# Conditioned trunk block: mLSTM and convolution branches, gated merge, convolutional FFN

A Trainium2 kernel in Tile, and a series of changes to it. Each change is traced through the code, then its result is given.

The kernel keeps activations as [128, 640] tiles, eight per model width, and runs a modulated norm, an mLSTM branch and a convolution branch side by side, a gated merge and a feed-forward part with a depthwise convolution. Weights arrive on the sync queue in groups of eight blocks; `prep` splits each group into a rounded half `hi` and a remainder `lo`, and `three` sums three TensorE products of halves into PSUM. Side work is written as generators, which `_Order` resumes by a modelled clock, and as `od.later` items such as convolution taps and modulation rows, which fill modelled gaps of VectorE. The pools have fixed slot counts: 38 for tag `A`, 21 for the tiles that `A2` makes, 4 for tag `ad`. Semaphores generated from the recorded accesses order the engines, and `tc.manual_schedule()` leaves the sequence of instructions to the kernel's own calls.

## The inputs

The reference program's inputs, by name, type and shape:

~~~text
x_prompt: float32 [1, 128, 1024]
x_sample: float32 [1, 512, 1024]
c: float32 [1, 1024]
state_C: float32 [1, 1, 2, 4, 128, 128]
state_n: float32 [1, 1, 2, 4, 128]
state_m: float32 [1, 1, 2, 4]
c_ctx: float32 [1024]
w_ada: float32 [1, 1024, 6144]
b_ada: float32 [1, 6144]
norm1_g: float32 [1, 1024]
w_in: float32 [1, 1024, 5136]
b_in: float32 [1, 5136]
mlstm_norm_g: float32 [1, 512]
w_proj_a: float32 [1, 512, 1024]
conv_dw_w: float32 [1, 31, 512]
conv_dw_b: float32 [1, 512]
conv_ln_g: float32 [1, 512]
conv_ln_b: float32 [1, 512]
w_proj_b: float32 [1, 512, 1024]
w_out: float32 [1, 1024, 1024]
norm2_g: float32 [1, 1024]
w_up: float32 [1, 1024, 5632]
ffn_dw_w: float32 [1, 3, 3, 2816]
ffn_dw_b: float32 [1, 2816]
w_down: float32 [1, 2816, 1024]
final_norm_g: float32 [1024]
~~~

## The kernel

This version passes the check below. Parts that the changes do not touch are left out, as marked.

~~~python
from contextlib import ExitStack
import numpy as np
import concourse.bass as bass
import concourse.tile as tile
from concourse import mybir
from concourse._compat import with_exitstack
F32 = mybir.dt.float32
F32R = mybir.dt.float32r
BF16 = mybir.dt.bfloat16
AF = mybir.ActivationFunctionType
ALU = mybir.AluOpType
P = 128
D = 1024
KD = D // P
NCTX = 128
NLAT = 512
T = NCTX + NLAT
TH = T // 2
NH = 4
NCH = T // P
CONV_W = 31
PADW = 15
TF = 656
D_FF = 2816
NF = D_FF // P
NFH = NF // 2
GRID_W = 64
ROWP = GRID_W + 1
NROW = NLAT // GRID_W
GF = NCTX + 1 + NROW * ROWP
EPS = 1e-6
QS = float(P) ** -0.5
BIG = 1e30
_COLS = {}
# ... lines 35 to 41 left out
NCOLS = _n
NSEL = 128 + 128 + 4 + 8 + 8
NMASK = 2 * 128
UPS = [list(range(0, NFH + 1)), list(range(NFH + 1, NF))]
DNS = [list(range(0, NFH)), list(range(NFH, NF))]
NPRE = 2
NA = 38
NA2 = 21
NACT2 = 10
NAD = 4
HOLE = 600.0
NB = 19
NC2 = 11
SLACK = 600.0
KQ = [("k", 0), ("k", 1), ("q", 0), ("q", 1), ("k", 2), ("k", 3), ("q", 2), ("q", 3)]
def _blocks():
    b = []
# ... lines 59 to 67 left out
    for m in range(8):
        for mm in range(NPRE) if m == 0 else (m + NPRE - 1,):
            if mm < 8:
                b += [(nm, k, mm) for nm in ("ga", "gb") for k in range(KD)]
        b += [("pa", k, m) for k in range(4)]
        b += [("pb", k, m) for k in range(4)]
# ... lines 74 to 78 left out
    for i, (fs, ks) in enumerate(zip(UPS, DNS)):
        for f in fs[2:] if i == 0 else fs:
            b += [("up", k, f) for k in range(KD)]
            b += [("up", k, NF + f) for k in range(KD)]
        for nm, npre in (("dn", 2),) if i == 0 else (("dnA", 3), ("dnB", 0)):
            b += [(nm, f, m) for m in range(npre) for f in ks[:-1]]
            b += [(nm, ks[-1], m) for m in range(npre)]
            b += [(nm, f, m) for m in range(npre, 8) for f in ks]
    return b
BLOCKS = _blocks()
GB = 8
NSTART = 2 * GB
NGRP = -(-len(BLOCKS) // GB)
class _Timed:
    def __init__(self, eng, order, key):
        self._eng, self._order, self._key = eng, order, key
    def __getattr__(self, name):
        fn = getattr(self._eng, name)
        def call(*args, **kw):
            ops = [a for a in (*args, *kw.values()) if hasattr(a, "tensor")]
            if self._key == "V":
                self._order.before(ops)
            self._order.issue(self._key, name, ops, kw)
            return fn(*args, **kw)
        return call
class _Order:
    LAT = 150.0
    def __init__(self):
        self.free = {}
        self.ready = {}
        self.side = []
        self.bg = {}
        self.line = None
        self.filling = False
    @property
    def now(self):
        return self.free.get("PE", 0.0)
    @staticmethod
    def _size(ap):
        n = 1
        for d in ap.shape[1:]:
            n *= d
        return n
    def cost(self, key, name, ops, kw):
        n = self._size(ops[0])
        if key == "PE":
            n = self._size(ops[2])
            if ops[2].tensor.dtype == F32:
                if kw.get("tile_position") is not None:
                    return n / 2.4 + 10
                return max(4 * n / 2.4, 213.0) if n >= P else 410.0
            return n / 2.4 + 3 if n >= 256 or ops[2].tensor.dtype == BF16 else 213.0
        if key == "S":
            return 95 + n / 1.2 + (93 if "accum_out" in kw else 0)
        if key == "V":
            fast = name in ("tensor_scalar", "tensor_copy", "memset")
            if name == "reciprocal":
                return 70 + 6.2 * n
            return (125 if name == "scalar_tensor_tensor" else 75) + n / (1.92 if fast else 0.96)
        if key == "G":
            return 70 + n * 1.1
        return ops[0].shape[0] * n * 4 / 360.0
    def issue(self, key, name, ops, kw):
        out, ins = ops[0], ops[1:]
        acc = kw.get("accum_out")
        t = max([self.free.get(key, 0.0)] + [self.ready.get(a.tensor.name, 0.0) for a in ins if a is not acc])
        if key == "Q":
            t = max(t, self.now)
        if key == "PE" and not kw.get("start", True):
            pass
        elif key in ("V", "S", "G"):
            t = max(t, self.ready.get(out.tensor.name, 0.0) - self.LAT)
        t += self.cost(key, name, ops, kw)
        self.free[key] = t
        done = t + (2000.0 if key == "Q" else self.LAT)
        for a in (out,) if acc is None else (out, acc):
            self.ready[a.tensor.name] = done
        if self.line is not None and key != "PE":
            self.line[0] = max(self.line[0], done)
    def before(self, ops):
        while self.bg and not self.filling:
            t = max(self.ready.get(a.tensor.name, 0.0) for a in ops[1:] or ops)
            if t < self.free.get("V", 0.0) + HOLE:
                break
            self.fill()
    def spawn(self, gen):
        t = [0.0, gen, False]
        self.side.append(t)
        self._go(t)
        return t
    def _go(self, t):
        outer, self.line = self.line, t
        t[0] = self.now
        try:
            t[0] += 1000.0 * (next(t[1]) or 0.0)
        except StopIteration:
            t[2] = True
            self.side.remove(t)
        self.line = outer
    def step(self):
        for t in list(self.side):
            if not t[2] and t[0] <= self.now:
                self._go(t)
        while self.bg and self.free.get("V", 0.0) < self.now + SLACK:
            self.fill()
    def finish(self, *tasks):
        for t in tasks:
            while not t[2]:
                first = min((s for s in self.side if s is not self.line), key=lambda s: s[0])
                self.free["PE"] = max(self.now, first[0])
                self._go(first)
                self.step()
    def later(self, tag, fn, lane=0):
        self.bg.setdefault(lane, []).append((tag, fn))
    def fill(self):
        outer, self.line = self.line, None
        self.filling = True
        lane = next(iter(self.bg))
        work = self.bg.pop(lane)
        work.pop(0)[1]()
        if work:
            self.bg[lane] = work
        self.line = outer
        self.filling = False
    def waits(self, tag):
        return any(t == tag for work in self.bg.values() for t, _ in work)
    def need(self, tag):
        while self.waits(tag):
            self.fill()
@with_exitstack
def tile_trunk(
    ctx: ExitStack,
    tc: tile.TileContext,
    xT: bass.AP,
# ... lines 213 to 224 left out
):
    nc = tc.nc
    od = _Order()
    V, S, G, PE, Q = (_Timed(e, od, k) for e, k in ((nc.vector, "V"), (nc.scalar, "S"), (nc.gpsimd, "G"),
                                                    (nc.tensor, "PE"), (nc.sync, "Q")))
    cp = ctx.enter_context(tc.tile_pool(name="cp", bufs=1))
    ap = ctx.enter_context(tc.tile_pool(name="ap", bufs=NA))
    sp = ctx.enter_context(tc.tile_pool(name="sp", bufs=3))
    wp = ctx.enter_context(tc.tile_pool(name="wp", bufs=3))
    sm = ctx.enter_context(tc.tile_pool(name="sm", bufs=2))
    pools = {}
    def psum_pools(nmm, nps):
        if pools:
            pools["stack"].close()
        pools["stack"] = st = ExitStack()
        pools["mm"] = st.enter_context(tc.tile_pool(name=f"mm{nmm}", bufs=nmm, space=bass.MemoryType.PSUM))
        pools["ps"] = st.enter_context(tc.tile_pool(name=f"ps{nps}", bufs=nps, space=bass.MemoryType.PSUM))
    psum_pools(2, 4)
    ctx.enter_context(tc.manual_schedule())
    first = ExitStack()
    adp = first.enter_context(tc.tile_pool(name="adp", bufs=6))
    def A(shape, dt=F32, name="a"):
        return ap.tile(shape, dt, tag="A", name=name)
    def small(shape, name):
        if shape[1] >= 64:
            return A(shape, name=name)
        return sm.tile(shape, F32, tag=name, name=name)
    def mm_ps():
        return pools["mm"].tile([P, 2, 512], F32, tag="mm", name="mm")
    def ps():
        return pools["ps"].tile([P, 512], F32, tag="ps", name="ps")
    def halves(t):
        return t[:, 0:T].rearrange("p (h n) -> p h n", h=2)
    HALF = [slice(0, TH), slice(TH, T)]
    cols = cp.tile([P, NCOLS], F32, name="cols")
    Q.dma_start(cols, cols_d)
    sel = cp.tile([P, NSEL], F32, name="sel")
# ... lines 262 to 264 left out
    def col(name, i=0):
        a = _COLS[name][0] + i
        return cols[:, a:a + 1]
    def colr(name):
        a, b = _COLS[name]
        return cols[:, a:b]
    bidx = {b: i for i, b in enumerate(BLOCKS)}
    stage = {}
    ready = {}
    lines = {}
    def load(g):
        if g in stage or g in ready or g >= NGRP:
            return
        t = sp.tile([P, GB * P], F32, tag="st", name="wst")
        Q.dma_start(t, w_d[g])
        stage[g] = t
    def prep(g):
        if g in ready or g >= NGRP:
            return
        load(g)
        src = stage.pop(g)
        hi = wp.tile([P, GB * P], F32R, tag="wh", name="wh")
        lo = wp.tile([P, GB * P], F32R, tag="wl", name="wl")
        def parts():
            S.activation(hi, src, AF.Copy)
            yield
            V.tensor_sub(lo, src, hi.bitcast(F32))
        ready[g] = (hi, lo)
        lines[g] = od.spawn(parts())
    state = {"g": -1}
    def W(b, width=P):
        g, o = divmod(bidx[b], GB)
        if g > state["g"]:
            state["g"] = g
            for gg in range(g, g + 3):
                prep(gg)
            for gg in range(g + 3, g + 5):
                if bidx[b] >= NSTART:
                    load(gg)
        if g in lines:
            od.finish(lines.pop(g))
        hi, lo = ready[g]
        return hi[:, o * P:o * P + width], lo[:, o * P:o * P + width]
    def three(out, whl, xhl, first, last):
        (wh, wl), (xh, xl) = whl, xhl
        for o, s in out:
            PE.matmul(o, lhsT=wh, rhs=xh[:, s], start=first, stop=False)
        for o, s in out:
            PE.matmul(o, lhsT=wh, rhs=xl[:, s], start=False, stop=False)
        for o, s in out:
            PE.matmul(o, lhsT=wl, rhs=xh[:, s], start=False, stop=last)
        od.step()
    def mtile(mat, m, ks, xs, pt=None, first=True, last=True):
        pt = mm_ps() if pt is None else pt
        outs = [(pt[:, h, 0:TH], HALF[h]) for h in range(2)]
        for i, k in enumerate(ks):
            three(outs, W((mat, k, m)), xs[i], first and i == 0, last and i == len(ks) - 1)
        return pt
    def split(src, name, hi=None, lo=None):
        hi = A([P, T], F32R, name + "h") if hi is None else hi
        lo = A([P, T], F32R, name + "l") if lo is None else lo
        S.activation(hi, src, AF.Copy)
        V.tensor_sub(lo, src, hi.bitcast(F32))
        return hi, lo
    ones32 = cp.tile([P, 32], F32, name="ones32")
    V.memset(ones32, 1.0)
    epsc = cp.tile([P, 1], F32, name="epsc")
    V.memset(epsc, EPS)
    bgrp = T // 4
    def colsum_into(pc, tile_, n, first, last):
        for g in range(4):
            PE.matmul(pc[32 * g:32 * g + 32, 0:n], lhsT=ones32, rhs=tile_[:, g * n:(g + 1) * n],
                      start=first, stop=last, tile_position=(0, 32 * g))
    def bcast(r, n):
        out = []
        for h in range(2):
            pt = ps()
            for j in range(2):
                g = 2 * h + j
                PE.matmul(pt[:, j * n:(j + 1) * n], lhsT=sel[:, 256 + g:257 + g].to_broadcast([P, P]), rhs=r,
                          start=True, stop=True)
            out.append(pt[:, 0:2 * n])
        return out
    def rstd(src, w, scale, name):
        y = small([P, w], name + "y")
        S.activation(y, src, AF.Sqrt, scale=scale, bias=epsc)
        v = small([P, w], name + "v")
        V.tensor_scalar(v, src, scale, EPS, op0=ALU.mult, op1=ALU.add)
        V.reciprocal(y, y)
        t = small([P, w], name + "t")
        V.tensor_mul(t, y, y)
        V.scalar_tensor_tensor(t, t, -0.5, v, op0=ALU.mult, op1=ALU.mult)
        V.scalar_tensor_tensor(y, t, 1.5, y, op0=ALU.add, op1=ALU.mult)
        return y
    def sqrt_table():
        t = small([P, 1], "warm")
        S.activation(t, epsc, AF.Sqrt)
# ... lines 362 to 368 left out
    def ada1_load(j):
        t = [adp.tile([P, 4, 256], F32, tag="ad1", name="adst") for _ in range(2)]
        for i in range(2):
            Q.dma_start(t[i], ada1_d[j, :, 4 * i:4 * i + 4, :])
        adst[j] = t
# ... lines 374 to 376 left out
    sc_pad = cp.tile([P, KD, 32], F32, name="sc_pad")
    V.memset(sc_pad, 0.0)
    V.tensor_scalar(sc_pad[:, :, 0:2], th.rearrange("p (k c) -> p k c", c=2), 0.5, None, op0=ALU.mult)
    mods = cp.tile([P, 48, 2], F32, name="mods")
    sc1p = cp.tile([P, 8], F32, name="sc1p")
    V.tensor_scalar(sc1p, colr("b_ada")[:, 8:16], 1.0, None, op0=ALU.add)
    halfc = cp.tile([P, 40], F32, name="halfc")
    HC = {}
# ... lines 385 to 402 left out
    def hcol(name, i):
        return halfc[:, HC[name] + i:HC[name] + i + 1]
    def modulate(src, sh, a1, j, name):
        for c, s in ((0, slice(0, NCTX)), (1, slice(NCTX, T))):
            V.tensor_scalar(src[:, s], src[:, s], a1[:, j, c:c + 1], sh[:, j, c:c + 1],
                            op0=ALU.mult, op1=ALU.add)
        return split(src, name)
    a1 = cp.tile([P, 8, 2], F32, name="a1")
    hs = []
    def ada1(j):
        st = adst.pop(j)
        pr = ps()
        for k in range(KD):
            g = k % 4
            PE.matmul(pr[32 * g:32 * g + 32, 0:256], lhsT=sc_pad[:, k, :], rhs=st[k // 4][:, k % 4, :],
                      start=(k < 4), stop=(k >= 4), tile_position=(0, 32 * g))
        mrow = small([P, 256], "mrow")
        S.activation(mrow, pr[:, 0:256], AF.Copy)
        return mrow
    def ada1_mods(j, mrow):
        pm = ps()
        for i in range(2):
            PE.matmul(pm[:, 128 * i:128 * i + 128], lhsT=mrow[:, 128 * i:128 * i + 128], rhs=adasel,
                      start=True, stop=True)
        V.tensor_scalar(mods[:, j, :], pm[:, 0:2], col("b_ada", j), None, op0=ALU.add)
        V.tensor_scalar(a1[:, j, :], pm[:, 128:130], sc1p[:, j:j + 1], col("norm1_g", j),
                        op0=ALU.add, op1=ALU.mult)
    def first_h(j):
        if j == 0:
            for h in range(2):
                V.tensor_mul(x[j][:, HALF[h]], x[j][:, HALF[h]], rb[h])
        else:
            V.tensor_mul(x[j], x[j], rbs)
        hs.append(modulate(x[j], mods, a1, j, "h"))
    def u0_k(j):
        for i, m in enumerate((0, 4, 1)):
            three([(pu[i][h], HALF[h]) for h in range(2)], W(("u", j, m)), hs[j], j == 0, j == KD - 1)
# ... lines 440 to 461 left out
    def glu_a(m, pa):
        y = A([P, T], name="gy")
        if isinstance(pa, list):
            for h in range(2):
                S.activation(y[:, HALF[h]], pa[h], AF.Identity, scale=0.5, bias=hcol("b_ua", m))
        else:
            S.activation(halves(y), pa[:, :, 0:TH], AF.Identity, scale=0.5, bias=hcol("b_ua", m))
        return y
    def glu_b(m, y, pb):
# ... lines 471 to 482 left out
        return g
    z = [None] * 4
    MID = CONV_W // 2
    def conv_tap(m, g, j):
        d = j - MID
        w = col("conv_w", m * CONV_W + j)
        if d == 0:
            z[m] = A([P, TF], name="z")
            V.tensor_scalar(z[m], g, w, col("conv_b", m), op0=ALU.mult, op1=ALU.add)
        else:
            a, b = max(0, -d), TF - max(0, d)
            V.scalar_tensor_tensor(z[m][:, a:b], g[:, a + d:b + d], w, z[m][:, a:b],
                                   op0=ALU.mult, op1=ALU.add)
    def add_conv(m, g):
        for j in [MID] + [j for j in range(CONV_W) if j != MID]:
            od.later("conv", lambda m=m, g=g, j=j: conv_tap(m, g, j), m % 2)
    y0 = glu_a(0, pu[0])
    y1 = glu_a(1, pu[2])
    add_conv(0, glu_b(0, y0, pu[1]))
    for m in range(1, 4):
        y = y1 if m == 1 else glu_a(m, mtile("u", m, range(KD), hs))
        pb = mtile("u", m + 4, range(KD), hs)
        add_conv(m, glu_b(m, y, pb))
    modp = cp.tile([P, 32, 2, 2], F32, name="modp")
    cb = []
    def ada_cond():
        for c in range(2):
            for i in range(2):
                t = A2([P, 512], name="cb")
                Q.dma_start(t, crow_d[c:c + 1, 512 * i:512 * i + 512].to_broadcast([P, 512]))
                e = A2([P, 512], name="cbt")
                S.activation(e, t, AF.Tanh, scale=0.5)
                V.scalar_tensor_tensor(t, e, 1.0, t, op0=ALU.add, op1=ALU.mult)
                V.tensor_scalar(t, t, 0.5, None, op0=ALU.mult)
                cb.append(t)
    adq = {}
    def ada_load(n):
        if n < 64:
            t, i = divmod(n, 2)
            st = adp2.tile([P, 512], F32, tag="ad", name="ad")
            Q.dma_start(st, ada2_d[t, :, 512 * i:512 * i + 512])
            adq[n] = st
    def ada_tile(n, c):
        t, i = divmod(n, 2)
        if n not in adq:
            ada_load(n)
        st = adq[n]
        junk = sm.tile([P, 512], BF16, tag="junk", name="junk", bufs=2)
        V.scalar_tensor_tensor(junk, st, 1.0, cb[2 * c + i], op0=ALU.mult, op1=ALU.mult,
                               accum_out=modp[:, t, i, c:c + 1])
        if c == 1:
            adq.pop(n)
            ada_load(n + NAD)
    def ada_done(a, b):
        V.tensor_add(mods[:, 16 + a:16 + b, :], modp[:, a:b, 0, :], modp[:, a:b, 1, :])
        V.tensor_add(mods[:, 16 + a:16 + b, :], mods[:, 16 + a:16 + b, :],
                     colr("b_ada")[:, 16 + a:16 + b].unsqueeze(2).to_broadcast([P, b - a, 2]))
    mid = ExitStack()
    mc = mid.enter_context(tc.tile_pool(name="mc", bufs=1))
    bp = mid.enter_context(tc.tile_pool(name="bp", bufs=NB))
    cp2 = mid.enter_context(tc.tile_pool(name="cp2", bufs=NC2))
    P1 = P + 1
    def B(shape, name):
        return bp.tile(shape, F32, tag="B", name=name)
    def C2(shape, name):
        return cp2.tile(shape, F32, tag="C", name=name)
    kT = []
    qT = []
    bqs = cp.tile([P, 4], F32, name="bqs")
    V.tensor_scalar(bqs, colr("b_q"), QS, None, op0=ALU.mult)
    def kq_tile(nm, m):
        pt = mtile(nm, m, range(KD), hs)
        t = A([P, T], name=nm)
        if nm == "k":
            S.activation(halves(t), pt[:, :, 0:TH], AF.Identity, bias=col("b_k", m))
            kT.append(t)
        else:
            S.activation(halves(t), pt[:, :, 0:TH], AF.Identity, scale=QS, bias=bqs[:, m:m + 1])
            qT.append(t)
    for nm, m in KQ[:4]:
        kq_tile(nm, m)
# ... lines 564 to 566 left out
    for c in range(NCH):
        t = B([P, NH, P1], "v")
        G.memset(t[:, :, P:P1], 1.0)
        va.append(t)
    pv = [mm_ps(), mm_ps()]
    pv = [pv[c // 2][:, c % 2, :] for c in range(4)] + [ps()]
    for k in range(KD):
        w = W(("v", k, 0), 512)
# ... lines 575 to 577 left out
    for c in range(NCH):
        V.tensor_tensor(va[c][:, :, 0:P], pv[c].rearrange("p (a b) -> p a b", a=NH),
                        vb.rearrange("p (a b) -> p a b", a=NH), op=ALU.add)
    pg = mtile("g", 0, range(KD), hs)
    GR = 64
    FW, BW = slice(0, 4), slice(32, 36)
    ca = mc.tile([P, NCH, P], F32, name="ca")
    ej = mc.tile([P, NCH, GR], F32, name="ej")
    decb = mc.tile([P, 8, NCH], F32, name="decb")
    ones64 = mc.tile([GR, P], F32, name="ones64")
    V.memset(ones64, 1.0)
    MR = A([P, T], F32R, name="MR")
    IR = A([P, T], F32R, name="IR")
    def gates():
        gi = A([GR, T], name="gi")
        S.activation(halves(gi), pg[0:GR, :, 0:TH], AF.Identity, bias=col("b_gi")[0:GR])
        az = A([GR, T], name="az")
        S.activation(halves(az), pg[GR:P, :, 0:TH], AF.Abs, bias=col("b_gf")[GR:P])
        lf = A([GR, T], name="lf")
        V.tensor_scalar(halves(lf), pg[GR:P, :, 0:TH], col("b_gf")[GR:P], 0.0, op0=ALU.add, op1=ALU.min)
        S.activation(az, az, AF.Exp, scale=-1.0)
        S.activation(az, az, AF.Ln, bias=1.0)
        V.tensor_sub(lf, lf, az)
# ... lines 601 to 609 left out
        M = A([GR, T], name="M")
        G.memset(M, 0.0)
        pk1 = A([P, T], name="pk1")
        yield
        V.tensor_tensor_scan(bc[FW, :], keep[FW, :], lf[FW, :], 0.0, op0=ALU.mult, op1=ALU.add)
        V.tensor_tensor_scan(bc[BW, ::-1], keep[BW, ::-1], lf[BW, ::-1], 0.0, op0=ALU.mult, op1=ALU.add)
# ... lines 616 to 646 left out
        Q.dma_start(om, me[:, 0:1])
        yield
        V.tensor_tensor(pk1[GR:P, :].rearrange("p (c l) -> p c l", l=P), arow.rearrange("p (c l) -> p c l", l=P),
                        ml[:, :].unsqueeze(2).to_broadcast([GR, NCH, P]), op=ALU.subtract)
# ... lines 651 to 653 left out
        V.tensor_tensor(inter.rearrange("p (c l) -> p c l", l=P), mp[:, :].unsqueeze(2).to_broadcast([GR, NCH, P]),
                        M3, op=ALU.subtract)
        S.activation(inter, inter, AF.Exp)
        dec = small([GR, NCH], "dec")
        V.tensor_sub(dec, mp, ml)
        S.activation(dec, dec, AF.Exp)
        for src, dst in ((M, MR), (inter, IR)):
            V.tensor_copy(dst[0:GR, :], src)
            V.tensor_sub(dst[GR:P, :], src, dst[0:GR, :].bitcast(F32))
        dg = small([GR, 8, NCH], "dg")
        V.tensor_tensor(dg, sel8[0:GR, :].unsqueeze(2).to_broadcast([GR, 8, NCH]),
                        dec[:, :].unsqueeze(1).to_broadcast([GR, 8, NCH]), op=ALU.mult)
        yield
        for c in range(NCH):
            pt = ps()
            PE.transpose(pt[:, 0:P], pk1[:, c * P:(c + 1) * P], ident)
            PE.transpose(pt[:, P:P + GR], mj[:, c * P:(c + 1) * P], ident[0:GR, 0:GR])
            V.tensor_copy(ca[:, c, 0:GR], pt[:, 0:GR])
            S.activation(ca[:, c, GR:P], pt[:, GR:P], AF.Exp)
            S.activation(ej[:, c, :], pt[:, P:P + GR], AF.Exp, scale=-1.0)
            yield
        pt = ps()
        PE.matmul(pt[:, 0:8 * NCH], lhsT=ones64, rhs=dg.rearrange("p a b -> p (a b)"), start=True, stop=True)
        V.tensor_copy(decb.rearrange("p a b -> p (a b)"), pt[:, 0:8 * NCH])
    Ca = mc.tile([P, 8, P + 1], F32, name="Ca")
    Q.dma_start(Ca, cst_d)
    mk0 = A([P, NMASK], name="mk0")
    Q.dma_start(mk0, mask_d)
    maskb = mc.tile([P, 2, 4, P], BF16, name="maskb")
    for d in range(2):
        V.tensor_copy(maskb[:, d], mk0[:, d * P:(d + 1) * P].unsqueeze(1).to_broadcast([P, 4, P]))
    identb = mc.tile([P, P], BF16, name="identb")
    V.tensor_copy(identb, ident)
    selM = mc.tile([P, 8], F32R, name="selM")
    V.tensor_copy(selM, sel[:, 268:276])
    hf_ = {}
    hA = []
    sgo = {}
    PR = {}
    def setup(p):
        hd = (2 * p, 2 * p + 1)
        kq, E, qp = [], [], {}
        for c in range(NCH):
            tok = slice(c * P, (c + 1) * P)
            pt = ps()
            for i, h in enumerate(hd):
                PE.transpose(pt[:, i * P:(i + 1) * P], kT[h][:, tok], ident)
            for i, h in enumerate(hd):
                PE.matmul(pt[:, (2 + i) * P:(3 + i) * P], lhsT=kT[h][:, tok], rhs=qT[h][:, tok],
                          start=True, stop=True)
            t = B([P, 2, 2, P], "kq")
            S.activation(t, pt.rearrange("p (a h l) -> p a h l", a=2, h=2), AF.Copy)
            kq.append(t)
            E.append(B([P, 2, 2, P], "E"))
            yield
        pe = ps()
        for d in range(2):
            for i, h in enumerate(hd):
                o = pe[:, (2 * d + i) * P:(2 * d + i + 1) * P]
                PE.matmul(o, lhsT=identb, rhs=maskb[:, d, 0, :], start=True, stop=False)
                PE.matmul(o, lhsT=selM[:, 4 * d + h:4 * d + h + 1].to_broadcast([P, P]), rhs=MR[:, 0:P],
                          start=False, stop=True)
        for d in range(2):
            for i, h in enumerate(hd):
# ... lines 718 to 736 left out
    def scan(p, d):
# ... lines 738 to 741 left out
        def pre(c, last):
            V.tensor_mul(E[c][:, d], kq[c][:, 1], E[c][:, d])
            if last:
                return None
            kw = C2([P, 2, P], "kw")
            for i, h in enumerate(hd):
                V.tensor_scalar(kw[:, i, :], kq[c][:, 0, i, :], ca[:, c, GR + row + h:GR + row + h + 1], None,
                                op0=ALU.mult)
            return kw
        kw = pre(order[0], False)
        for n, c in enumerate(order):
# ... lines 753 to 772 left out
            rd = sm.tile([P, 2], F32, tag="rd", name="rd", bufs=4)
# ... lines 774 to 837 left out
    def conv_norm():
        while od.waits("conv"):
            yield
        pc = ps()
        for m in range(4):
            colsum_into(pc, z[m], nz, m == 0, m == 3)
        mu = small([P, nz], "mu")
        V.tensor_scalar(mu, pc[:, 0:nz], 1.0 / 512, None, op0=ALU.mult)
        yield
        mb = bcast(mu, nz)
        pc = ps()
        for m in range(4):
            for h in range(2):
                s = slice(2 * nz * h, 2 * nz * (h + 1))
                V.tensor_sub(z[m][:, s], z[m][:, s], mb[h])
            sq = A([P, TF], name="zsq")
            S.activation(sq, z[m], AF.Square)
            yield
            colsum_into(pc, sq, nz, m == 0, m == 3)
        rz = rstd(pc[:, 0:nz], nz, 1.0 / 512, "rs")
        yield
        rb = bcast(rz, nz)
        for m in range(4):
            for h in range(2):
                s = slice(2 * nz * h, 2 * nz * (h + 1))
                V.tensor_mul(z[m][:, s], z[m][:, s], rb[h])
            V.tensor_scalar(z[m], z[m], hcol("ln_g", m), hcol("ln_b", m), op0=ALU.mult, op1=ALU.add)
            t = A([P, TF], name="zt")
            S.activation(t, z[m], AF.Tanh)
            y = A([P, T], name="zy")
            V.scalar_tensor_tensor(y[:, 0:NCTX], t[:, 0:NCTX], 1.0, z[m][:, 0:NCTX], op0=ALU.add, op1=ALU.mult)
            V.scalar_tensor_tensor(y[:, NCTX:T], t[:, NCTX + PADW:T + PADW], 1.0, z[m][:, NCTX + PADW:T + PADW],
                                   op0=ALU.add, op1=ALU.mult)
            zs.append(split(y, "z"))
            yield
    sgt = {}
    def gate_tile(nm, m):
        pt = mtile(nm, m, range(KD), hs)
        t = A([P, T], name=nm)
        S.activation(halves(t), pt[:, :, 0:TH], AF.Tanh, scale=0.5, bias=hcol("b_" + nm, m))
        sgt[nm, m] = t
    for m in range(4):
        pt = mtile("o", m, range(KD), hs)
        t = A([P, T], name="sgo")
        S.activation(halves(t), pt[:, :, 0:TH], AF.Tanh, scale=0.5, bias=hcol("b_o", m))
        V.tensor_scalar(t, t, 1.0, hcol("mlstm_g", m), op0=ALU.add, op1=ALU.mult)
        sgo[m] = t
    t_cn = od.spawn(conv_norm())
    mg = []
    ap2 = adp2 = None
    def A2(shape, dt=F32, name="b"):
        return ap2.tile(shape, dt, tag="B", name=name)
    for m in range(8):
        for mm in range(NPRE) if m == 0 else (m + NPRE - 1,):
            if mm < 8:
                gate_tile("ga", mm)
                gate_tile("gb", mm)
        if m == 0:
            od.finish(t_ml)
            od.finish(t_cn, *t_ho)
            mid.close()
            ap2 = ctx.enter_context(tc.tile_pool(name="ap2", bufs=NA2))
            adp2 = ctx.enter_context(tc.tile_pool(name="adp2", bufs=NAD))
            psum_pools(3, 2)
            ada_cond()
            for n in range(NAD):
                ada_load(n)
            for n in range(64):
                tag = ("g1", "m2", "m2", "g2")[n // 16]
                for c in range(2):
                    od.later(tag, lambda n=n, c=c: ada_tile(n, c))
                for n1, a, b in ((15, 0, 8), (47, 8, 24), (63, 24, 32)):
                    if n == n1:
                        od.later(tag, lambda a=a, b=b: ada_done(a, b))
        sg = [sgt.pop(("ga", m)), sgt.pop(("gb", m))]
        for i, (nm, src) in enumerate((("pa", hA), ("pb", zs))):
            pt = mtile(nm, m, range(4), src)
            V.scalar_tensor_tensor(halves(sg[i]), halves(sg[i]), 1.0, pt[:, :, 0:TH], op0=ALU.add, op1=ALU.mult)
        V.tensor_add(sg[0], sg[0], sg[1])
        if m < 8:
            mg.append(split(sg[0], "mg", A2([P, T], F32R, "mgh"), A2([P, T], F32R, "mgl")))
        else:
            mg.append(split(sg[0], "mg"))
    PIECES = [[(0, 0, NCTX), (1, NCTX, TH)], [(1, TH, T)]]
    def mhalf(mat, m, ks, xs, h, pt=None, first=True, last=True):
        pt = mm_ps()[:, h, 0:TH] if pt is None else pt
        for i, k in enumerate(ks):
            three([(pt, HALF[h])], W((mat, k, m)), xs[i], first and i == 0, last and i == len(ks) - 1)
        return pt
    def residual(xj, pt, gate, h):
        for c, a, b in PIECES[h]:
            V.scalar_tensor_tensor(xj[:, a:b], pt[:, a - h * TH:b - h * TH], gate[:, c:c + 1], xj[:, a:b],
                                   op0=ALU.mult, op1=ALU.add)
    x2 = []
    for m in range(8):
        t = A([P, T], name="x2")
        Q.dma_start(t, xT[m])
        x2.append(t)
    pend = []
    hgrp = TH // 4
    def norm_add(m, h, pc):
        sq = A([P, TH], name="sq2")
        S.activation(sq, x2[m][:, HALF[h]], AF.Square)
        pend.append((sq, pc, m))
    def norm_flush():
        while pend:
            sq, pc, m = pend.pop(0)
            colsum_into(pc, sq, hgrp, m == 0, m == 7)
    def bcast_half(r):
        pt = ps()
        for g in range(4):
            PE.matmul(pt[:, g * hgrp:(g + 1) * hgrp], lhsT=sel[:, 256 + g:257 + g].to_broadcast([P, P]), rhs=r,
                      start=True, stop=True)
        return pt[:, 0:TH]
    a2 = cp.tile([P, 8, 2], F32, name="a2")
# ... lines 953 to 974 left out
    g1h = cp.tile([P, 8, 2], F32, name="g1h")
# ... lines 976 to 995 left out
    def lat_rows(t):
        return t[:, NCTX + 1:GF].rearrange("p (r w) -> p r w", w=ROWP)
    acts = {}
    def ffn_gate(f, pgt):
        g = gb_[f % 2]
        S.activation(g[:, 0:NCTX], pgt[:, 0, 0:NCTX], AF.Copy)
        S.activation(lat_rows(g)[:, 0:3, 0:GRID_W], pgt[:, 0, NCTX:TH].rearrange("p (r w) -> p r w", w=GRID_W), AF.Copy)
        S.activation(lat_rows(g)[:, 3:8, 0:GRID_W], pgt[:, 1, 0:TH].rearrange("p (r w) -> p r w", w=GRID_W), AF.Copy)
        acc = A([P, TF], name="acc")
        V.tensor_scalar(acc[:, 0:GF], g[:, 0:GF], col("ffn_w", 9 * f + 4), col("ffn_b", f), op0=ALU.mult, op1=ALU.add)
        for dw in (-1, 1):
            a, b = max(0, -dw), GF - max(0, dw)
            V.scalar_tensor_tensor(acc[:, a:b], g[:, a + dw:b + dw], col("ffn_w", 9 * f + 4 + dw), acc[:, a:b],
                                   op0=ALU.mult, op1=ALU.add)
        L0 = NCTX + 1
        for dh in (-1, 1):
            for dw in (-1, 0, 1):
                off = dh * ROWP + dw
                a, b = max(L0, L0 - dh * ROWP), min(GF, GF - dh * ROWP)
                b = min(b, GF - off)
                V.scalar_tensor_tensor(acc[:, a:b], g[:, a + off:b + off], col("ffn_w", 9 * f + 4 + 3 * dh + dw),
                                       acc[:, a:b], op0=ALU.mult, op1=ALU.add)
        ge = A([P, T], name="ge")
        S.activation(ge[:, 0:NCTX], acc[:, 0:NCTX], AF.Gelu_apprx_tanh)
        S.activation(ge[:, NCTX:T].rearrange("p (r w) -> p r w", w=GRID_W), lat_rows(acc)[:, :, 0:GRID_W],
                     AF.Gelu_apprx_tanh)
        return ge
    def ffn_act(f, ge, pvt):
        V.tensor_mul(halves(ge), halves(ge), pvt[:, :, 0:TH])
        if f in range(0, NACT2) or f in range(NFH + 1, NFH + 1 + NACT2):
            acts[f] = split(ge, "act", A2([P, T], F32R, "ah"), A2([P, T], F32R, "al"))
        else:
            acts[f] = split(ge, "act")
    def ffn_tile(f):
        ge = ffn_gate(f, mtile("up", f, range(KD), h2))
        ffn_act(f, ge, mtile("up", NF + f, range(KD), h2))
    first3 = [0, NF, 1]
    pts = [mm_ps() for _ in first3]
    for h in range(2):
        if h == 1:
            od.finish(t_n2[1])
        for pt, m in zip(pts, first3):
            mhalf(("upA", "upB")[h], m, range(KD), h2, h, pt=pt[:, h, 0:TH])
            if h == 1 and m == 0:
                ge0 = ffn_gate(0, pt)
            if h == 1 and m == NF:
                ffn_act(0, ge0, pt)
    ge1 = ffn_gate(1, pts[2])
    ffn_act(1, ge1, mtile("up", NF + 1, range(KD), h2))
    for f in UPS[0][2:]:
        if f == NACT2 - 2:
            od.need("g2")
        ffn_tile(f)
    ks = DNS[0]
    pts = [mtile("dn", m, ks[:-1], [acts[f] for f in ks[:-1]], last=False) for m in range(2)]
    for m in range(8):
        if m < 2:
            pt = mtile("dn", m, ks[-1:], [acts[ks[-1]]], pt=pts[m], first=False)
        else:
            pt = mtile("dn", m, ks, [acts[f] for f in ks])
        for h in range(2):
            residual(x2[m], pt[:, h, 0:TH], g2c[:, m, :], h)
    for f in ks:
        acts.pop(f)
    for f in UPS[1]:
        ffn_tile(f)
    ks = DNS[1]
    def final(h, pc):
        r3 = rstd(pc[:, 0:hgrp], hgrp, 1.0 / D, "rs")
        yield
        rb = bcast_half(r3)
        s = HALF[h]
        for j in range(KD):
            V.scalar_tensor_tensor(x2[j][:, s], x2[j][:, s], col("final_g", j), rb, op0=ALU.mult, op1=ALU.mult)
            Q.dma_start(yT[j, :, s], x2[j][:, s])
            if h == 0:
                yield
    for h in range(2):
        mat = ("dnA", "dnB")[h]
        pc3 = None
        npre = 3 if h == 0 else 0
        pts = [mhalf(mat, m, ks[:-1], [acts[f] for f in ks[:-1]], h, last=False) for m in range(npre)]
        for m in range(8):
# ... lines 1079 to 1091 left out
def _columns(v):
    v = np.asarray(v)
    r = v.reshape(-1, v.shape[-1] // P, P)
    return np.transpose(r, (2, 0, 1)).reshape(P, -1)
def _layout(inputs):
# ... lines 1097 to 1110 left out
    def put(name, v):
        s = _COLS[name]
        cols[:, s[0]:s[1]] = v
# ... lines 1114 to 1176 left out
    C = f["state_C"][0, 0].reshape(8, P, P)
# ... lines 1178 to 1180 left out
_INS = ["xT", "cols", "crow", "sel", "mask", "vbias", "ada1", "ada2", "w", "cst"]
_OUTS = [("yT", (KD, P, T)), ("ocst", (P, 8, P + 1)), ("om", (64, 1))]
def kernel(**inputs):
# ... lines 1184 to 1188 left out
    for name in _INS:
        a = np.ascontiguousarray(lay[name])
        arrays[f"in_{name}"] = a
        args.append(nc.dram_tensor(f"in_{name}", a.shape, mybir.dt.from_np(a.dtype), kind="ExternalInput").ap())
    for name, shape in _OUTS:
        args.append(nc.dram_tensor(f"out_{name}", shape, F32, kind="ExternalOutput").ap())
# ... lines 1195 to 1208 left out
~~~

## The check

Each version is built for the chip and then run in the instruction-level simulator with its race detector on. The run must end, and the outputs must be finite and agree with the reference within bounds. A version can fail by a data race (a PSUM bank conflict among them), a semaphore race, a deadlock, NaN or inf, wrong values, a read of memory that it has not written, or a refusal by the build. The simulator fills memory that was never written with NaN and refuses most reads of bytes that still belong to an earlier tile. Tile gives a tile its slot at its first write; tiles of one tag take their slots in the order in which the code first writes them, while other ready work may be reordered; a deadlock over slots is found when the kernel is built.

## Change 1, to the kernel above

~~~diff
--- before.py
+++ after.py
@@ -301,8 +301,6 @@
             for gg in range(g + 3, g + 5):
                 if bidx[b] >= NSTART:
                     load(gg)
-        if g in lines:
-            od.finish(lines.pop(g))
         hi, lo = ready[g]
         return hi[:, o * P:o * P + width], lo[:, o * P:o * P + width]
     def three(out, whl, xhl, first, last):
@@ -519,7 +517,7 @@
     def ada_load(n):
         if n < 64:
             t, i = divmod(n, 2)
-            st = adp2.tile([P, 512], F32, tag="ad", name="ad")
+            st = sp.tile([P, 512], F32, tag="ad", name="ad", bufs=2)
             Q.dma_start(st, ada2_d[t, :, 512 * i:512 * i + 512])
             adq[n] = st
     def ada_tile(n, c):
@@ -527,7 +525,7 @@
         if n not in adq:
             ada_load(n)
         st = adq[n]
-        junk = sm.tile([P, 512], BF16, tag="junk", name="junk", bufs=2)
+        junk = sm.tile([P, 512], BF16, tag="junk", name="junk", bufs=1)
         V.scalar_tensor_tensor(junk, st, 1.0, cb[2 * c + i], op0=ALU.mult, op1=ALU.mult,
                                accum_out=modp[:, t, i, c:c + 1])
         if c == 1:
~~~

The change drops the `od.finish(lines.pop(g))` call from `W`, moves the `ad` tiles into `sp` with two slots, and gives `junk` one slot. Two things are to be checked: whether each group's `lo` is written by `parts` before `three` reads it, and whether the `NAD` loads issued ahead by `ada_load` can all obtain `ad` slots without a circular wait.

`prep` spawns `parts`, which issues `S.activation(hi, src, AF.Copy)`, yields, and writes `lo` only when resumed. The deleted lines ran that task to its end before `W` returned. Now it waits for `od.step()` or another task's `od.finish`, and `three` calls `od.step()` after its third loop has read `wl`. A `W` call that preps a group and returns it at once, as for group 0, lets the matmul precede the write. That is a fault, but one that shows only when a finished build is simulated.

At `m == 0`, `for n in range(NAD):` issues four DMAs into four `ad` tiles, and the tag has two slots. Loads 0 and 1 take them. Load 2 needs tile 0 or 1 released, which takes both its reads, `ada_tile(n, 0)` and `ada_tile(n, 1)`.

Those calls enter `bg` through `od.later` only after the four loads. Under `tc.manual_schedule()` each engine keeps the kernel's own order, so load 2 waits on the sync queue for a slot, the slot waits for VectorE's reads of tile 0, and those reads likely stand behind VectorE work that needs weight loads queued behind load 2. The build stops there, before any `lo` is read.

Verdict: it deadlocks.

Result: the version deadlocked.

~~~text
DeadlockException: Deadlock detected!
Tile ad_3210 (needed by I-3211, InstDMACopy from kernel.py::102) is waiting for a slot of tag 'ad' (without tag= or offset=, a tile's tag is its name) of pool 'sp' (bufs=2); all of that tag's slots are held by ad_3206, ad_3208.
If the tiles on a line above must be live at the same time, raise bufs= for their tag or give some of them another tag.
  line 1193, in kernel: with tile.TileContext(nc) as tc:
~~~

## Change 2, to the kernel above

This one passes the check and is taken as given; a later change starts from it.

~~~diff
--- before.py
+++ after.py
@@ -914,7 +914,7 @@
             pt = mtile(nm, m, range(4), src)
             V.scalar_tensor_tensor(halves(sg[i]), halves(sg[i]), 1.0, pt[:, :, 0:TH], op0=ALU.add, op1=ALU.mult)
         V.tensor_add(sg[0], sg[0], sg[1])
-        if m < 8:
+        if m < (NA2 - 4) // 2:
             mg.append(split(sg[0], "mg", A2([P, T], F32R, "mgh"), A2([P, T], F32R, "mgl")))
         else:
             mg.append(split(sg[0], "mg"))
@@ -1022,7 +1022,7 @@
         return ge
     def ffn_act(f, ge, pvt):
         V.tensor_mul(halves(ge), halves(ge), pvt[:, :, 0:TH])
-        if f in range(0, NACT2) or f in range(NFH + 1, NFH + 1 + NACT2):
+        if f in range(0, NA2 // 2) or f in range(NFH + 1, NFH + 1 + NA2 // 2):
             acts[f] = split(ge, "act", A2([P, T], F32R, "ah"), A2([P, T], F32R, "al"))
         else:
             acts[f] = split(ge, "act")
@@ -1043,7 +1043,7 @@
     ge1 = ffn_gate(1, pts[2])
     ffn_act(1, ge1, mtile("up", NF + 1, range(KD), h2))
     for f in UPS[0][2:]:
-        if f == NACT2 - 2:
+        if f == (NA2 - 4) // 2:
             od.need("g2")
         ffn_tile(f)
     ks = DNS[0]
~~~

## Change 3, to the kernel above

~~~diff
--- before.py
+++ after.py
@@ -508,9 +508,9 @@
     def ada_cond():
         for c in range(2):
             for i in range(2):
-                t = A2([P, 512], name="cb")
+                t = A([P, 512], name="cb")
                 Q.dma_start(t, crow_d[c:c + 1, 512 * i:512 * i + 512].to_broadcast([P, 512]))
-                e = A2([P, 512], name="cbt")
+                e = A([P, 512], name="cbt")
                 S.activation(e, t, AF.Tanh, scale=0.5)
                 V.scalar_tensor_tensor(t, e, 1.0, t, op0=ALU.add, op1=ALU.mult)
                 V.tensor_scalar(t, t, 0.5, None, op0=ALU.mult)
@@ -519,7 +519,7 @@
     def ada_load(n):
         if n < 64:
             t, i = divmod(n, 2)
-            st = adp2.tile([P, 512], F32, tag="ad", name="ad")
+            st = sp.tile([P, 512], F32, tag="ad", name="ad", bufs=2)
             Q.dma_start(st, ada2_d[t, :, 512 * i:512 * i + 512])
             adq[n] = st
     def ada_tile(n, c):
@@ -527,7 +527,7 @@
         if n not in adq:
             ada_load(n)
         st = adq[n]
-        junk = sm.tile([P, 512], BF16, tag="junk", name="junk", bufs=2)
+        junk = sm.tile([P, 512], BF16, tag="junk", name="junk", bufs=1)
         V.scalar_tensor_tensor(junk, st, 1.0, cb[2 * c + i], op0=ALU.mult, op1=ALU.mult,
                                accum_out=modp[:, t, i, c:c + 1])
         if c == 1:
~~~

The change allocates the `cb` and `cbt` tiles from `A` instead of `A2`, moves the `ad` tiles into `sp` with two slots, and gives `junk` one slot. Two things are to be checked: whether the `NA` slots suffice while four `cb` tiles stay live, and whether the `NAD` loads issued ahead by `ada_load` can obtain `ad` slots without a circular wait.

`ada_cond()` runs at `m == 0`, after `od.finish(t_cn, *t_ho)`. Live in tag `A` are the eight pairs of `hs` (16 tiles), which `gate_tile` still reads for `mm` 2 to 7; four pairs in `zs` and four in `hA` (16), which `pb` and `pa` read; and `ga` and `gb` for `mm` 0 and 1 (4). That is 36 of 38 slots.

The first turn takes one slot for `cb` and one for `cbt`, reaching 38; `cbt` is released after the `scalar_tensor_tensor`, leaving 37. The second `cb` makes 38 again, and the second `cbt` would be the 39th. A `cb` tile is freed only by `ada_tile`, queued by `od.later` further down, and the other 36 are read by matmuls and merges issued after `ada_cond()`. Under `tc.manual_schedule()` that `S.activation` waits for reads standing behind it.

The `ad` tag holds a second fault: `for n in range(NAD):` issues four loads into two slots before any `ada_tile`. It stands after `ada_cond()` in the code, so the missing `A` slot is met first.

Verdict: it deadlocks.

Result: the version deadlocked.

~~~text
DeadlockException: Deadlock detected!
Tile cbt_3190 (needed by I-3191, InstActivation from kernel.py::102) is waiting for a slot of tag 'A' of pool 'ap' (bufs=38); all of that tag's slots are held by cb_3182, cb_3188, ga_2968, ga_3106, gb_3049, gb_3163, hAh_2073, hAh_2075, hAh_2575, hAh_2577, hAl_2074, hAl_2076, hAl_2576, hAl_2578, hh_239, hh_262, hh_319, hh_364, hh_415, hh_460, hh_501, hh_552, hl_240, hl_263, hl_320, hl_365, hl_416, hl_461, hl_502, hl_553, zh_2916, zh_2936, zh_2964, zh_2992, zl_2917, zl_2937, zl_2965, zl_2993.
If the tiles on a line above must be live at the same time, raise bufs= for their tag or give some of them another tag.
  line 1195, in kernel: with tile.TileContext(nc) as tc:
~~~

## Change 4, on top of change 2

~~~diff
--- before.py
+++ after.py
@@ -46,10 +46,7 @@
 DNS = [list(range(0, NFH)), list(range(NFH, NF))]
 NPRE = 2
 NA = 38
-NA2 = 21
-NACT2 = 10
-NAD = 4
-HOLE = 600.0
+NA2 = 18
 NB = 19
 NC2 = 11
 SLACK = 600.0
@@ -96,8 +93,6 @@
         fn = getattr(self._eng, name)
         def call(*args, **kw):
             ops = [a for a in (*args, *kw.values()) if hasattr(a, "tensor")]
-            if self._key == "V":
-                self._order.before(ops)
             self._order.issue(self._key, name, ops, kw)
             return fn(*args, **kw)
         return call
@@ -109,7 +104,6 @@
         self.side = []
         self.bg = {}
         self.line = None
-        self.filling = False
     @property
     def now(self):
         return self.free.get("PE", 0.0)
@@ -155,12 +149,6 @@
             self.ready[a.tensor.name] = done
         if self.line is not None and key != "PE":
             self.line[0] = max(self.line[0], done)
-    def before(self, ops):
-        while self.bg and not self.filling:
-            t = max(self.ready.get(a.tensor.name, 0.0) for a in ops[1:] or ops)
-            if t < self.free.get("V", 0.0) + HOLE:
-                break
-            self.fill()
     def spawn(self, gen):
         t = [0.0, gen, False]
         self.side.append(t)
@@ -184,7 +172,7 @@
     def finish(self, *tasks):
         for t in tasks:
             while not t[2]:
-                first = min((s for s in self.side if s is not self.line), key=lambda s: s[0])
+                first = min((s for s in self.side), key=lambda s: s[0])
                 self.free["PE"] = max(self.now, first[0])
                 self._go(first)
                 self.step()
@@ -192,14 +180,12 @@
         self.bg.setdefault(lane, []).append((tag, fn))
     def fill(self):
         outer, self.line = self.line, None
-        self.filling = True
         lane = next(iter(self.bg))
         work = self.bg.pop(lane)
         work.pop(0)[1]()
         if work:
             self.bg[lane] = work
         self.line = outer
-        self.filling = False
     def waits(self, tag):
         return any(t == tag for work in self.bg.values() for t, _ in work)
     def need(self, tag):
@@ -301,8 +287,6 @@
             for gg in range(g + 3, g + 5):
                 if bidx[b] >= NSTART:
                     load(gg)
-        if g in lines:
-            od.finish(lines.pop(g))
         hi, lo = ready[g]
         return hi[:, o * P:o * P + width], lo[:, o * P:o * P + width]
     def three(out, whl, xhl, first, last):
@@ -519,7 +503,7 @@
     def ada_load(n):
         if n < 64:
             t, i = divmod(n, 2)
-            st = adp2.tile([P, 512], F32, tag="ad", name="ad")
+            st = sp.tile([P, 512], F32, tag="ad", name="ad", bufs=2)
             Q.dma_start(st, ada2_d[t, :, 512 * i:512 * i + 512])
             adq[n] = st
     def ada_tile(n, c):
@@ -527,18 +511,17 @@
         if n not in adq:
             ada_load(n)
         st = adq[n]
-        junk = sm.tile([P, 512], BF16, tag="junk", name="junk", bufs=2)
+        junk = sm.tile([P, 512], BF16, tag="junk", name="junk", bufs=1)
         V.scalar_tensor_tensor(junk, st, 1.0, cb[2 * c + i], op0=ALU.mult, op1=ALU.mult,
                                accum_out=modp[:, t, i, c:c + 1])
         if c == 1:
             adq.pop(n)
-            ada_load(n + NAD)
+            ada_load(n + 2)
     def ada_done(a, b):
         V.tensor_add(mods[:, 16 + a:16 + b, :], modp[:, a:b, 0, :], modp[:, a:b, 1, :])
         V.tensor_add(mods[:, 16 + a:16 + b, :], mods[:, 16 + a:16 + b, :],
                      colr("b_ada")[:, 16 + a:16 + b].unsqueeze(2).to_broadcast([P, b - a, 2]))
     mid = ExitStack()
-    mc = mid.enter_context(tc.tile_pool(name="mc", bufs=1))
     bp = mid.enter_context(tc.tile_pool(name="bp", bufs=NB))
     cp2 = mid.enter_context(tc.tile_pool(name="cp2", bufs=NC2))
     P1 = P + 1
@@ -581,10 +564,10 @@
     pg = mtile("g", 0, range(KD), hs)
     GR = 64
     FW, BW = slice(0, 4), slice(32, 36)
-    ca = mc.tile([P, NCH, P], F32, name="ca")
-    ej = mc.tile([P, NCH, GR], F32, name="ej")
-    decb = mc.tile([P, 8, NCH], F32, name="decb")
-    ones64 = mc.tile([GR, P], F32, name="ones64")
+    ca = cp.tile([P, NCH, P], F32, name="ca")
+    ej = cp.tile([P, NCH, GR], F32, name="ej")
+    decb = cp.tile([P, 8, NCH], F32, name="decb")
+    ones64 = cp.tile([GR, P], F32, name="ones64")
     V.memset(ones64, 1.0)
     MR = A([P, T], F32R, name="MR")
     IR = A([P, T], F32R, name="IR")
@@ -675,16 +658,16 @@
         pt = ps()
         PE.matmul(pt[:, 0:8 * NCH], lhsT=ones64, rhs=dg.rearrange("p a b -> p (a b)"), start=True, stop=True)
         V.tensor_copy(decb.rearrange("p a b -> p (a b)"), pt[:, 0:8 * NCH])
-    Ca = mc.tile([P, 8, P + 1], F32, name="Ca")
+    Ca = cp.tile([P, 8, P + 1], F32, name="Ca")
     Q.dma_start(Ca, cst_d)
     mk0 = A([P, NMASK], name="mk0")
     Q.dma_start(mk0, mask_d)
-    maskb = mc.tile([P, 2, 4, P], BF16, name="maskb")
+    maskb = cp.tile([P, 2, 4, P], BF16, name="maskb")
     for d in range(2):
         V.tensor_copy(maskb[:, d], mk0[:, d * P:(d + 1) * P].unsqueeze(1).to_broadcast([P, 4, P]))
-    identb = mc.tile([P, P], BF16, name="identb")
+    identb = cp.tile([P, P], BF16, name="identb")
     V.tensor_copy(identb, ident)
-    selM = mc.tile([P, 8], F32R, name="selM")
+    selM = cp.tile([P, 8], F32R, name="selM")
     V.tensor_copy(selM, sel[:, 268:276])
     hf_ = {}
     hA = []
@@ -884,7 +867,7 @@
         sgo[m] = t
     t_cn = od.spawn(conv_norm())
     mg = []
-    ap2 = adp2 = None
+    ap2 = None
     def A2(shape, dt=F32, name="b"):
         return ap2.tile(shape, dt, tag="B", name=name)
     for m in range(8):
@@ -897,11 +880,8 @@
             od.finish(t_cn, *t_ho)
             mid.close()
             ap2 = ctx.enter_context(tc.tile_pool(name="ap2", bufs=NA2))
-            adp2 = ctx.enter_context(tc.tile_pool(name="adp2", bufs=NAD))
             psum_pools(3, 2)
             ada_cond()
-            for n in range(NAD):
-                ada_load(n)
             for n in range(64):
                 tag = ("g1", "m2", "m2", "g2")[n // 16]
                 for c in range(2):
~~~

The change sets `NA2` to 18, removes `before` and the `finish` call in `W`, moves `mc` tiles into `cp`, and loads `ad` through two `sp` slots without initial prefetch. Two things are to be checked: whether `parts` writes each group's `lo` before `three` reads it, and whether the `A`, `B` and `ad` slots suffice for all tiles live together.

`spawn` runs `parts` only to its `yield`, so `prep` issues `S.activation(hi, src, AF.Copy)` and leaves `V.tensor_sub(lo, src, hi.bitcast(F32))` pending. The version it starts from closed this gap with `od.finish(lines.pop(g))` in `W`. Without it, the task waits for `step` or for a `finish` of another task, and `three` calls `od.step()` below all three matmul loops.

For the first block `state["g"]` is -1, so one `W` call preps groups 0, 1 and 2 and returns group 0's pair. The third loop's `lhsT=wl` is then issued before any write of that `lo`. The Trainium skill's architecture page says that engines synchronise only through semaphores. The read has no earlier write to wait for; the later `tensor_sub` waits for the matmul instead. TensorE therefore multiplies by bytes that no instruction has written.

The slots hold. Tag `B` of `ap2` needs four `cb` tiles and seven `mg` pairs, 18 of 18. The eighth pair goes to `A` after the last `gate_tile` read of `hs`. Each `ad` load beyond the first follows both reads of an earlier tile, so two slots serve. The unwritten `lo` remains.

Verdict: it reads memory that it has not written, or goes out of bounds.

Result: the version read memory that it had not written, or went out of bounds.

~~~text
RuntimeError: Attempt to read data for sbuf tensor wl_271 (id: 57) accessed memory that's uninitialized
~~~
